# A change to a kernel

A Trainium2 kernel in raw Bass. Each change is traced through the code before it is run; then its result is given, and at the end why.

## The inputs

From the reference program:

~~~python
D_MODEL = 1024
BATCH = 1
SEQ = 256
DEPTH = 2
CHUNK = 64
N_EVEN = (DEPTH + 1) // 2
N_ODD = DEPTH // 2
CONV_DIM = D_MODEL // 2
SHORT_CONV_K = 3
HGRN_WIDTH = D_MODEL // 2
HGRN_HEAD_DIM = 128
HGRN_HEADS = HGRN_WIDTH // HGRN_HEAD_DIM
IN_SPLITS = [CONV_DIM, 2 * CONV_DIM, 3 * CONV_DIM,
             3 * CONV_DIM + HGRN_WIDTH, 3 * CONV_DIM + 2 * HGRN_WIDTH,
             3 * CONV_DIM + 3 * HGRN_WIDTH]
IN_PROJ_DIM = 3 * CONV_DIM + 4 * HGRN_WIDTH
CONF_K = 31
D_FF = 2816
N_EXPERTS = 8
TOP_K = 2
D_FF_EXPERT = 3584
EPS = 1e-6
kernel_name = "hybrid_shortconv_hgrn2_conformer_moe"
_drawn_inputs = setup_inputs
def setup_inputs(seed: int = 0) -> dict:
    key = jax.random.key(seed)
    ks = jax.random.split(key, 32)
    D = D_MODEL
    nrm = lambda k, shape, fan_in: jax.random.normal(k, shape, jnp.float32) * (fan_in ** -0.5)
    gain = lambda k, shape: 1.0 + 0.02 * jax.random.normal(k, shape, jnp.float32)
    small = lambda k, shape: 0.01 * jax.random.normal(k, shape, jnp.float32)
    return {
        'x': jax.random.normal(ks[0], (BATCH, SEQ, D), jnp.float32),
        'ev_norm_mix': gain(ks[1], (N_EVEN, D)),
        'ev_w_in': nrm(ks[2], (N_EVEN, D, IN_PROJ_DIM), D),
        'ev_conv_w': nrm(ks[3], (N_EVEN, SHORT_CONV_K, CONV_DIM), SHORT_CONV_K),
        'hgrn_lower_bounds': 0.1 * jax.random.normal(ks[4], (DEPTH + 1, HGRN_WIDTH), jnp.float32),
        'ev_gnorm': gain(ks[5], (N_EVEN, HGRN_HEAD_DIM)),
        'ev_w_out': nrm(ks[6], (N_EVEN, D, D), D),
        'ev_norm_ffn': gain(ks[7], (N_EVEN, D)),
        'ev_ffn_w1': nrm(ks[8], (N_EVEN, D, D_FF), D),
        'ev_ffn_w3': nrm(ks[9], (N_EVEN, D, D_FF), D),
        'ev_ffn_w2': nrm(ks[10], (N_EVEN, D_FF, D), D_FF),
        'od_norm_mix': gain(ks[11], (N_ODD, D)),
        'od_w_pw1': nrm(ks[12], (N_ODD, D, 2 * D), D),
        'od_b_pw1': small(ks[13], (N_ODD, 2 * D)),
        'od_w_dw': nrm(ks[14], (N_ODD, CONF_K, D), CONF_K),
        'od_b_dw': small(ks[15], (N_ODD, D)),
        'od_ln_g': gain(ks[16], (N_ODD, D)),
        'od_ln_b': small(ks[17], (N_ODD, D)),
        'od_w_pw2': nrm(ks[18], (N_ODD, D, D), D),
        'od_b_pw2': small(ks[19], (N_ODD, D)),
        'od_norm_ffn': gain(ks[20], (N_ODD, D)),
        'od_router': nrm(ks[21], (N_ODD, D, N_EXPERTS), D),
        'od_moe_w1': nrm(ks[22], (N_ODD, N_EXPERTS, D, D_FF_EXPERT), D),
        'od_moe_w3': nrm(ks[23], (N_ODD, N_EXPERTS, D, D_FF_EXPERT), D),
        'od_moe_w2': nrm(ks[24], (N_ODD, N_EXPERTS, D_FF_EXPERT, D), D_FF_EXPERT),
        'final_norm': gain(ks[25], (D,)),
    }
def setup_inputs(seed=0):
    import zlib
    import numpy as np
    out = dict(_drawn_inputs(seed))
    spreads = {}
    factors = {'ev_norm_ffn': 2.796,
     'od_b_pw1': 26.824,
     'od_b_dw': 3.247,
     'od_ln_b': 38.491,
     'od_b_pw2': 5.549,
     'od_norm_ffn': 2.941,
     'final_norm': 22.2,
     'od_ln_g': 2.863,
     'ev_gnorm': 2.939}
    for name, (base, spread) in spreads.items():
        noise = np.random.default_rng([zlib.crc32(name.encode()), seed]).standard_normal(out[name].shape)
        drawn = base * np.exp(spread * noise) if base else spread * noise
        out[name] = __import__('jax').numpy.asarray(drawn.astype(out[name].dtype))
    for name, factor in factors.items():
        out[name] = (out[name] * factor).astype(out[name].dtype)
    return out
~~~

## The kernel

This version passes the check below. Parts that the changes do not touch are left out, as marked.

~~~python
from contextlib import ExitStack
import numpy as np
import concourse.bass as bass
from concourse import mybir
P = 128
F32 = mybir.dt.float32
F32R = mybir.dt.float32r
U8 = mybir.dt.uint8
U32 = mybir.dt.uint32
I32 = mybir.dt.int32
ALU = mybir.AluOpType
ACT = mybir.ActivationFunctionType
AX = mybir.AxisListType
EPS = 1e-6
T = 256
TT = T // P
D = 1024
KD = D // P
CONV = 512
HEADS = 4
TAPS = 3
CHUNK = 64
CONF_K = 31
FF = 2816
FE = 3584
# ... lines 26 to 31 stand in the diff
AHEAD = 2
N_IN, N_OUT, N_UP, N_DOWN, N_PW1, N_PW2 = 14, 4, 22, 11, 8, 4
U_OUT = N_IN
U_UP = U_OUT + N_OUT
U_DOWN = U_UP + N_UP
U_PW1 = U_DOWN + N_DOWN
U_PW2 = U_PW1 + N_PW1
DENSE = U_PW2 + N_PW2
CHUNKS = FE // 512
# ... lines 41 to 47 left out
V_BDW, V_LNG, V_LNB, V_BA, V_BB, V_LOW, V_CW, V_DW = 0, 1, 2, 3, 4, 5, 8, 11
NV = V_DW + CONF_K
# ... lines 50 to 60 left out
def build_program(nc, x, ev_norm_mix, ev_w_in, ev_conv_w, hgrn_lower_bounds, ev_gnorm, ev_w_out,
# ... lines 62 to 64 left out
    with ExitStack() as ctx:
        def sb(name, shape, dt=F32):
            return ctx.enter_context(nc.sbuf_tensor(name, shape, dt))
        def sem(name):
            return ctx.enter_context(nc.semaphore(name))
# ... lines 70 to 74 left out
        act_hi = sb("act_hi", [P, FF * 2], F32R)
        act_lo = sb("act_lo", [P, FF * 2], F32R)
# ... lines 77 to 79 left out
        xs = sb("xs", [P, TT, D])
        work = sb("work", [P, 6144])
        row = sb("row", [P, D])
        cst = sb("cst", [P, 4 * P])
        masks = sb("masks", [P, LEVELS, P], U8)
        vecT = sb("vecT", [P, KD, NV])
        router = sb("router", [P, KD, E])
        ss = sb("ss", [P, TT])
        ms = sb("ms", [P, TT])
        rstd = sb("rstd", [P, TT])
        mhalf = sb("mhalf", [P, 8])
        lowm = sb("lowm", [P, 4])
        lowe = sb("lowe", [P, 3, 4])
# ... lines 93 to 98 left out
        lnst = sb("lnst", [P, TT, 2, 6])
        lnmv = sb("lnmv", [P, TT, 2])
        lg = sb("lg", [P, TT, E])
# ... lines 102 to 108 left out
        msk = sb("msk", [P, TT, E])
        rank = sb("rank", [P, TT, RC])
        gate = sb("gate", [P, TT, RC])
        counts = sb("counts", [P, E], I32)
# ... lines 113 to 118 stand in the diff
        k_t = work[:, 0:1024]
        bsum = work[:, 1024:2048]
        v_t = work[:, 2048:3072].rearrange("p (t c) -> p t c", t=TT)
# ... lines 122 to 130 left out
        glu = work[:, 0:KD * (T + PAD)].rearrange("p (c t) -> p c t", c=KD)
        dwc = work[:, 2304:4352].rearrange("p (c t) -> p c t", c=KD)
        sg = [work[:, 4352:4864], work[:, 4864:5376]]
        zz = [work[:, 0:512], work[:, 512:1024]]
        xTf = work[:, 0:2048].rearrange("p (c t) -> p c t", c=KD)
# ... lines 136 to 138 left out
        xg_hi, xg_lo = xT_hi[:, 0:D], xT_lo[:, 0:D]
        y_hi, y_lo = xT_hi[:, D:2 * D], xT_lo[:, D:2 * D]
        xs_hi = act_hi[:, FE:FE + 2 * D].rearrange("p (t c) -> p t c", t=TT)
        xs_lo = act_lo[:, FE:FE + 2 * D].rearrange("p (t c) -> p t c", t=TT)
        ps = ctx.enter_context(nc.psum_tensor("ps", [P, 8, 512], F32))
        landed = [sem(f"landed{i}") for i in range(RAW)]
# ... lines 145 to 150 stand in the diff
        lo_done = sem("lo_done")
        unit_done = sem("unit_done")
        zeroed = sem("zeroed")
        sq_done = sem("sq_done")
        ms_ready = sem("ms_ready")
        rstd_ready = sem("rstd_ready")
# ... lines 157 to 159 left out
        xl_done = sem("xl_done")
        vec_turned = sem("vec_turned")
        low_dif = sem("low_dif")
        masks_ready = sem("masks_ready")
        low_exp = sem("low_exp")
        dve_own = sem("dve_own")
# ... lines 166 to 191 left out
        res_added = sem("res_added")
# ... lines 193 to 197 left out
        glu_done = sem("glu_done")
        conv_step = sem("conv_step")
# ... lines 200 to 215 left out
        rank_done = sem("rank_done")
        routed = sem("routed")
# ... lines 218 to 224 left out
        act_turned = sem("act_turned")
# ... lines 226 to 232 left out
        comb_added = sem("comb_added")
# ... lines 234 to 237 left out
        def hi_unit(k):
            return w_hi[:, k % SPLIT, :]
        def lo_unit(k):
            return w_lo[:, k % SPLIT, :]
        def split_hi(act, k, turn=0):
            act.wait_ge(landed[k % RAW], 16 * turn + 16 * (k // RAW + 1))
            if k >= SPLIT:
                act.wait_ge(unit_done, RAW * turn + k - SPLIT + 1)
            act.activation(hi_unit(k), raw[:, k % RAW, :], ACT.Copy).then_inc(hi_done, 1)
        def split_lo(dve, k, turn=0):
            dve.wait_ge(hi_done, RAW * turn + k + 1)
            dve.tensor_tensor(lo_unit(k), raw[:, k % RAW, :], hi_unit(k).bitcast(F32),
                              ALU.subtract).then_inc(lo_done, 1)
        def load(sp, k, src, turn=0):
            if k >= RAW:
                sp.wait_ge(lo_done, RAW * turn + k - RAW + 1)
            sp.dma_start(raw[:, k % RAW, :].rearrange("p (r n) -> p r n", r=src.shape[1]),
                         src).then_inc(landed[k % RAW], 16)
# ... lines 256 to 258 left out
            return w[k0 * P:(k0 + k) * P, :].rearrange("(k p) n -> p k n", p=P)
        block = ctx.enter_context(nc.Block())
        @block.sync
# ... lines 262 to 269 stand in the diff
                for m in range(3):
                    load(sp, U_UP + 2 * m, cols(w1, i * 768 + 256 * m, 256), i)
                    load(sp, U_UP + 2 * m + 1, cols(w3, i * 768 + 256 * m, 256), i)
# ... lines 273 to 284 left out
            def expert_loads(e, p):
                e1, e3, e2 = one(od_moe_w1, e), one(od_moe_w3, e), one(od_moe_w2, e)
                for k in range(PER_PASS):
                    if k < 4 * CHUNKS:
                        src = (e1 if k % 4 < 2 else e3)[k % 2 * 512:k % 2 * 512 + 512, k // 4 * 512:(k // 4 + 1) * 512]
                        src = src.rearrange("(k p) n -> p k n", p=P)
                    else:
                        src = rows(e2, 2 * (k - 4 * CHUNKS), 2)
# ... lines 293 to 295 left out
            sp.wait_ge(routed, 1)
# ... lines 297 to 306 left out
            for t in range(TT):
                sp.wait_ge(fin_ready, t + 1)
                sp.dma_start(out[0, t * P:(t + 1) * P, :], xs[:, t, :]).then_inc(out_done, 16)
            sp.wait_ge(out_done, 16 * TT)
        @block.gpsimd
# ... lines 312 to 326 stand in the diff
            norm(0)
            pool.wait_ge(o_sum, TT)
            pool.tensor_scalar(osq[:, 0:8], oss[:, :], 1.0 / P, EPS, ALU.mult, ALU.add).then_inc(o_ms, 1)
            pool.wait_ge(o_ms, 1)
            pool.tensor_tensor(orstd[:, :], osq[:, 0:8], mhalf[:, :], ALU.pow).then_inc(o_rstd, 1)
# ... lines 332 to 342 left out
            pool.tensor_scalar(ms[:, :], lnmv[:, :, 1], 1.0, EPS, ALU.mult, ALU.add).then_inc(ln_ms, 1)
            pool.wait_ge(ln_ms, 1)
            pool.tensor_tensor(rstd[:, :], ms[:, :], mhalf[:, 0:TT], ALU.pow).then_inc(ln_rstd, 1)
            pool.wait_ge(ln_ready, 2)
            norm(3)
            pool.wait_ge(xs_ready, 8)
            load_row(final_norm.unsqueeze(0))
# ... lines 350 to 370 stand in the diff
                for j in range(4):
                    act.wait_ge(turned, 4 * n + j + 1)
                    act.activation(xT_hi[:, 512 * j:512 * (j + 1)], ps[:, b0 + j, :], ACT.Copy).then_inc(xh_done, 1)
            def tick(k):
                if k + AHEAD < DENSE:
                    split_hi(act, k + AHEAD)
# ... lines 377 to 387 stand in the diff
                if k == 2:
                    act.wait_ge(fg_ready, 1)
                    act.activation(dec[1], dec[0], ACT.Ln).then_inc(ln_done, 1)
                if k == 3:
                    act.wait_ge(k_ready, 1)
                    act.wait_ge(ln_done, 1)
                    act.wait_ge(unit_done, 4)
                    act.activation(dec[0].rearrange("p (b n) -> p b n", b=2), ps[:, 2:4, :],
                                   ACT.Copy).then_inc(q_copied, 1)
                if k == 4:
                    act.wait_ge(masks_ready, 1)
                if k in (4, 5, 6, 7):
                    act.wait_ge(unit_done, k + 1)
                    into = (v_t if k < 6 else gq)[:, :, 256 * (k % 2):256 * (k % 2 + 1)]
                    act.activation(into, ps[:, k % 2, :].rearrange("p (t c) -> p t c", t=TT),
                                   ACT.Copy).then_inc(in_copied, 1)
                if k in (8, 11):
                    act.wait_ge(unit_done, k + 1)
# ... lines 406 to 412 left out
                if k in (10, 13):
                    half = (k - 10) // 3
                    act.wait_ge(ab_read, half + 1)
                    act.activation(act_hi[:, 512 * half:512 * (half + 1)], ax, ACT.Copy).then_inc(ya_hi, 1)
                if k == 12:
                    act.wait_ge(in_copied, 4)
                    act.activation(row[:, :], row[:, :], ACT.Silu).then_inc(g_silu, 1)
                    act.wait_ge(scored, 2 * LEVELS + 1)
                    act.activation(sc[:, 1, :, :], ps[:, 4, :].rearrange("p (h t) -> p h t", h=HEADS),
                                   ACT.Copy).then_inc(cross_copied, 1)
            for j in range(N_OUT):
# ... lines 424 to 428 left out
                if j == 1:
                    for b in range(2):
# ... lines 431 to 437 stand in the diff
                k = U_UP + 2 * m
                split_hi(act, k + AHEAD, i)
                act.wait_ge(unit_done, RAW * i + k + 1)
                act.activation(up_s[m % 3], ps[:, 2 * (m % 3), :], ACT.Silu).then_inc(up_silu, 1)
                split_hi(act, k + 1 + AHEAD, i)
                act.wait_ge(up_mul, 3 * i + m + 1)
                act.activation(act_hi[:, bass.ds(i * 1536 + 512 * m, 512)], up_p[m % 3], ACT.Copy).then_inc(up_hi, 1)
            with act.Fori(0, PAIRS // 3) as i:
                for m in range(3):
                    up_ticks(m, i)
            for m in range(PAIRS // 3 * 3, PAIRS):
# ... lines 449 to 455 stand in the diff
                tick(U_PW1 + 2 * j)
                tick(U_PW1 + 2 * j + 1)
                act.wait_ge(unit_done, U_PW1 + 2 * j + 2)
                if j >= 2:
                    act.wait_ge(glu_done, 2 * (j - 1))
                for m in range(2):
# ... lines 462 to 485 stand in the diff
            act.activation(ge[:, :], gd[:, :], ACT.Exp).then_inc(ge_done, 1)
            def gather_hi(n, r):
                act.wait_ge(gathered, 2 * n + r - 1)
                act.activation(xg_hi[:, 512 * r:512 * (r + 1)], ps[:, 5, :], ACT.Copy).then_inc(gath_hi, 1)
            def y_round(p):
                act.wait_ge(unit_done, PER_PASS * p + DENSE)
                act.wait_ge(selT_done, p + 1)
                act.wait_ge(comb_added, 2 * p + 1)
                act.activation(y_hi.rearrange("p (b n) -> p b n", b=2), ps[:, 6:8, :], ACT.Copy,
                               scale=gate_slot[:, 0:1]).then_inc(yh_done, 1)
            def expert_pass(p, own_gather, g_off):
# ... lines 497 to 502 left out
                for k in range(PER_PASS):
# ... lines 504 to 510 left out
                    if k % 4 == 1 and 1 <= c <= CHUNKS:
                        act.wait_ge(act_turned, CHUNKS * p + c + 1)
                        act.activation(act_hi[:, 512 * (c - 1):512 * c], ps[:, 4, :], ACT.Copy).then_inc(ah_done, 1)
# ... lines 514 to 520 left out
            act.wait_ge(routed, 1)
            passes = act.alloc_register("act_passes")
            act.reg_mov(passes, E)
            with act.Fori(0, E) as e:
# ... lines 525 to 528 left out
                with act.Else():
                    act.nop()
# ... lines 531 to 538 stand in the diff
            def link(ins):
                own[0] += 1
                ins.then_inc(dve_own, 1)
                dve.wait_ge(dve_own, own[0])
            def tick(k):
# ... lines 544 to 552 stand in the diff
                for j in range(4):
# ... lines 554 to 561 stand in the diff
                        ins.then_inc(res_added, 1)
# ... lines 563 to 579 stand in the diff
            link(dve.reciprocal(lows[:, :], lows[:, :]))
            link(dve.tensor_tensor(lb[:, :], lowe[:, 0, :], lows[:, :], ALU.mult))
            link(dve.tensor_scalar(olb[:, :], lb[:, :], -1.0, 1.0, ALU.mult, ALU.add))
            link(dve.memset(keep, 1.0))
# ... lines 584 to 620 left out
            def conv_half(half):
# ... lines 622 to 625 left out
                dve.tensor_tensor(upad[:, :, TAPS - 1:], ps[:, 1 - half, :].rearrange("p (c t) -> p c t", c=2), a2,
                                  ALU.mult).then_inc(dve_own, 1)
                dve.wait_ge(dve_own, own[0])
                for tap in range(TAPS):
                    for c in range(2):
                        wt = vecT[:, 2 * half + c, V_CW + tap:V_CW + tap + 1]
# ... lines 632 to 639 left out
            def gate_half(half):
                dve.wait_ge(unit_done, 11 + 3 * half)
                dve.tensor_tensor(ax, ax, ps[:, half, :], ALU.mult).then_inc(ab_read, 1)
                dve.wait_ge(ya_hi, half + 1)
# ... lines 644 to 650 stand in the diff
                        part = dec[0][:, T * hd:T * (hd + 1)]
                        ins = dve.tensor_scalar(part, part, olb[:, hd:hd + 1], lb[:, hd:hd + 1], ALU.mult, ALU.add)
                    ins.then_inc(fg_ready, 1)
                    dve.wait_ge(fg_ready, 1)
                    dve.tensor_scalar(k_t, dec[0], -1.0, 1.0, ALU.mult, ALU.add).then_inc(k_ready, 1)
                if k == 2:
# ... lines 657 to 659 left out
                    last = bsum.rearrange("p (h c t) -> p h c t", h=HEADS, c=4)[:, :, :, CHUNK - 1]
# ... lines 661 to 671 left out
                if k == 9 or k == 12:
                    conv_half((k - 9) // 3)
# ... lines 674 to 680 stand in the diff
                                           gnorm_row[:, :].unsqueeze(1).to_broadcast([P, 8, P]), ALU.mult))
            for j in range(N_OUT):
                tick(U_OUT + j)
# ... lines 684 to 697 left out
                if j == 1:
                    for b in range(2):
                        dve.wait_ge(yb_hi, b + 1)
# ... lines 701 to 708 stand in the diff
                k = U_UP + 2 * m
                split_lo(dve, k + AHEAD, i)
                split_lo(dve, k + 1 + AHEAD, i)
                dve.wait_ge(unit_done, RAW * i + k + 2)
                dve.wait_ge(up_silu, 3 * i + m + 1)
                dve.tensor_tensor(up_p[m % 3], up_s[m % 3], ps[:, 2 * (m % 3) + 1, :], ALU.mult).then_inc(up_mul, 1)
# ... lines 715 to 720 left out
                    up_ticks(m, i)
            for m in range(PAIRS // 3 * 3, PAIRS):
# ... lines 723 to 730 stand in the diff
            todo = []
            steps = [0]
# ... lines 733 to 740 stand in the diff
                    else:
                        ins = dve.scalar_tensor_tensor(dwc[:, c, :], glu[:, c, tap:tap + T], wt, dwc[:, c, :],
                                                       ALU.mult, ALU.add)
                    ins.then_inc(conv_step, 1)
                    steps[0] += 1
                del todo[:n]
            for j in range(N_PW1 // 2):
# ... lines 748 to 751 left out
                for m in range(2):
                    c = 2 * j + m
                    dve.scalar_tensor_tensor(glu[:, c, PAD:], ps[:, 4 + 2 * (j % 2), T * m:T * (m + 1)],
# ... lines 755 to 761 stand in the diff
                dve.tensor_tensor(h[:, t, :], h[:, t, :], row[:, :], ALU.add).then_inc(bias_added, 1)
            conv_taps(len(todo))
# ... lines 764 to 776 stand in the diff
                dve.wait_ge(z_hi, j + 1)
                dve.tensor_tensor(act_lo[:, 512 * j:512 * (j + 1)], zz[j % 2],
# ... lines 779 to 792 stand in the diff
            for t in range(TT):
                ins = dve.max_index(topi[:, t, :], top[:, t, :], lg[:, t, :])
            dve.tensor_tensor(gd[:, :].unsqueeze(2), top[:, :, 1:2], top[:, :, 0:1], ALU.subtract).then_inc(gd_ready, 1)
            link(ins)
# ... lines 797 to 801 left out
            dve.tensor_tensor(msk[:, :, :], oh[:, 0, :, :], oh[:, 1, :, :], ALU.add).then_inc(mask_ready, 1)
# ... lines 803 to 809 left out
            for t in range(TT):
                ins = dve.scalar_tensor_tensor(gate[:, t, 0:E], oh[:, 1, t, :], g12[:, t, 1:2], gate[:, t, 0:E],
                                               ALU.mult, ALU.add)
            link(ins)
            dve.tensor_copy(gate[:, :, E + 1:RC], gate[:, :, 0:E])
            dve.memset(gate[:, :, E:E + 1], 0.0).then_inc(mul_done, 1)
# ... lines 816 to 828 stand in the diff
                    dve.tensor_scalar(selg[:, t, :], iota, at, gate[:, t, bass.ds(col, 1)], ALU.is_equal, ALU.mult)
                    ins = dve.tensor_scalar(sel[:, t, :], iota, at, None, ALU.is_equal)
# ... lines 831 to 835 left out
            def y_rest(p):
                dve.wait_ge(yh_done, p + 1)
                dve.scalar_tensor_tensor(y_lo.rearrange("p (b n) -> p b n", b=2), ps[:, 6:8, :], gate_slot[:, 0:1],
                                         y_hi.rearrange("p (b n) -> p b n", b=2).bitcast(F32),
                                         ALU.mult, ALU.subtract).then_inc(yl_done, 1)
            def add_combined(p, t):
# ... lines 842 to 845 left out
                ins.then_inc(comb_added, 1)
# ... lines 847 to 890 left out
            dve.wait_ge(routed, 1)
# ... lines 892 to 905 left out
        def _(pe):
            def three(into, a_hi, a_lo, b_hi, b_lo, start, stop):
# ... lines 908 to 917 stand in the diff
                ins.then_inc(unit_done, 1)
            def by_token(k, bank):
                pe.wait_ge(lo_done, k + 1)
                for t in range(TT):
                    for c in range(KD):
                        at = slice(T * c + P * t, T * c + P * (t + 1))
                        wt = slice(256 * c, 256 * (c + 1))
                        ins = three(ps[:, bank, 256 * t:256 * (t + 1)], xT_hi[:, at], xT_lo[:, at],
                                    hi_unit(k)[:, wt], lo_unit(k)[:, wt], c == 0, c == KD - 1)
# ... lines 927 to 939 stand in the diff
                    pe.wait_ge(xs_ready, 2 * n + t + 1)
                    for c in range(KD):
                        ins = pe.transpose(ps[:, b0 + c // 2, T * (c % 2) + P * t:T * (c % 2) + P * (t + 1)],
                                           xs[:, t, P * c:P * (c + 1)], ident)
                        if t == TT - 1 and c % 2:
                            ins.then_inc(turned, 1)
            def score(level):
# ... lines 947 to 953 left out
                for t in range(TT):
                    if level:
                        pe.wait_ge(masked, 2 * (level - 1) + t + 1)
                    for hd in range(HEADS):
# ... lines 958 to 972 stand in the diff
                if k in (6, 7, 8, 9):
                    pe.wait_ge(in_copied, k - 5)
# ... lines 975 to 980 left out
                if k == 13:
                    pe.wait_ge(in_copied, 6)
# ... lines 983 to 989 stand in the diff
                    pe.wait_ge(dec_ready, CROSS)
                    pe.wait_ge(masked, 2 * LEVELS)
                    for hd in range(HEADS):
                        ins = pe.matmul(ps[:, 4, P * hd:P * (hd + 1)], dec[0][:, T * hd:T * hd + P],
# ... lines 994 to 996 left out
            for hd in range(HEADS):
                at = slice(P * hd, P * (hd + 1))
                ins = pe.matmul(ps[:, 6, at], sc[:, 0, hd, :], v_t[:, 0, at], start=True, stop=True)
            ins.then_inc(o_done, 1)
            for hd in range(HEADS):
                at = slice(P * hd, P * (hd + 1))
# ... lines 1003 to 1014 left out
                        ins.then_inc(yb_turned, 1)
            for b in range(2):
# ... lines 1017 to 1027 stand in the diff
            with pe.Fori(1, PAIRS // 3) as i:
                for m in range(3):
                    up_pair(m, i)
            for m in range(PAIRS // 3 * 3, PAIRS):
                up_pair(m)
            pe.wait_ge(up_mul, PAIRS - 2)
            for j in range(N_DOWN):
# ... lines 1035 to 1076 stand in the diff
                    pe.wait_ge(gath_lo, 2 * n - 1)
                for c in range(4):
                    ch = slice(512 * r + P * c, 512 * r + P * (c + 1))
# ... lines 1080 to 1084 left out
            def combine(p, t):
                if t == 0:
                    pe.wait_ge(yl_done, p + 1)
                    pe.wait_ge(comb_added, 2 * p + 1)
                    pe.wait_ge(al_done, CHUNKS * p + 1)
                else:
                    pe.wait_ge(comb_added, 2 * p + 2)
                for half in range(2):
                    at = slice(512 * half, 512 * (half + 1))
# ... lines 1094 to 1096 left out
            def expert_pass(p, own_gather, g_off):
# ... lines 1098 to 1102 left out
                for k in range(PER_PASS):
                    c = k // 4
                    if k < 4 * CHUNKS:
# ... lines 1106 to 1108 left out
                        for r in range(4):
                            ch = 4 * (k % 2) + r
                            at = slice(SLOTS * ch, SLOTS * (ch + 1))
                            wt = slice(512 * r, 512 * (r + 1))
# ... lines 1113 to 1115 left out
                    else:
# ... lines 1117 to 1121 left out
                        for r in range(2):
                            at = slice(SLOTS * (2 * j + r), SLOTS * (2 * j + r + 1))
                            for half in range(2):
                                wt = slice(D * r + 512 * half, D * r + 512 * (half + 1))
# ... lines 1126 to 1190 left out
~~~

## The check

Each version is built for the chip and then run in the instruction-level simulator with its race detector on. The run must end, and the outputs must be finite and agree with the reference within bounds. A version can fail by a data race, a semaphore race, a deadlock, NaN or inf, wrong values, a read of memory that it has not written, or a refusal by the build. The simulator fills memory that was never written with NaN and refuses most reads of bytes that still belong to an earlier tile.

## Change 1, to the kernel above

~~~diff
--- before.py
+++ after.py
@@ -26,6 +26,8 @@
 E = 8
 SLOTS = P
 PAD = CONF_K - 1
+DVE_TILES = 5
+DIAGS = 8
 UNIT = 2048
 RAW = 6
 SPLIT = 3
@@ -113,6 +115,7 @@
         gate_slot = sb("gate_slot", [P, 1])
         ident, upper, ones, iota = (cst[:, P * i:P * (i + 1)] for i in range(4))
         gnorm_row = sb("gnorm_row", [P, P])
+        diag = sb("diag", [P, DIAGS, P])
         dec = [xs[:, 0, :], xs[:, 1, :]]
         vec_rows = work[0:NV, 0:D]
         mask_rows = work[:, 2048:3072]
@@ -145,6 +148,13 @@
         x_in = sem("x_in")
         cst_in = sem("cst_in")
         vec_in = sem("vec_in")
+        masks_in = sem("masks_in")
+        gnorm_in = sem("gnorm_in")
+        router_in = sem("router_in")
+        tile_done = sem("tile_done")
+        diag_ready = sem("diag_ready")
+        diag_used = sem("diag_used")
+        pconv_done = sem("pconv_done")
         row_in = sem("row_in")
         out_done = sem("out_done")
         hi_done = sem("hi_done")
@@ -262,8 +272,22 @@
         def _(sp):
             for t in range(TT):
                 sp.dma_start(h[:, t, :], x[0, t * P:(t + 1) * P, :]).then_inc(x_in, 16)
+            sp.dma_start(cst[:, :], const_f32).then_inc(cst_in, 16)
             for k in range(N_IN):
                 load(sp, k, cols(w_in, IN_COLS[k], 256))
+                if k == 0:
+                    for r, v in ((V_BDW, od_b_dw), (V_LNG, od_ln_g), (V_LNB, od_ln_b)):
+                        sp.dma_start(vec_rows[r:r + 1, :], v[0:1, :]).then_inc(vec_in, 16)
+                    sp.dma_start(vec_rows[V_BA:V_BA + 2, :], od_b_pw1.rearrange("a (r c) -> (a r) c", r=2)).then_inc(vec_in, 16)
+                    sp.dma_start(vec_rows[V_DW:V_DW + CONF_K, :], od_w_dw[0]).then_inc(vec_in, 16)
+                    for a in range(2):
+                        at = slice(a * CONV, (a + 1) * CONV)
+                        sp.dma_start(vec_rows[V_LOW:V_LOW + 3, at], hgrn_lower_bounds).then_inc(vec_in, 16)
+                        sp.dma_start(vec_rows[V_CW:V_CW + TAPS, at], ev_conv_w[0]).then_inc(vec_in, 16)
+                if k == 2:
+                    sp.dma_start(mask_rows, const_masks).then_inc(masks_in, 16)
+                    sp.dma_start(gnorm_row[:, :], ev_gnorm[0:1, :].to_broadcast([P, P])).then_inc(gnorm_in, 16)
+                    sp.dma_start(router[:, :, :], od_router[0].rearrange("(k p) e -> p k e", p=P)).then_inc(router_in, 16)
             for j in range(N_OUT):
                 load(sp, U_OUT + j, rows(w_out, 2 * j, 2))
             with sp.Fori(0, PAIRS // 3) as i:
@@ -312,15 +336,14 @@
         def _(pool):
             def load_row(vec):
                 pool.dma_start(row[:, :], vec.to_broadcast([P, D])).then_inc(row_in, 16)
-            def inverse_root(n, into, src, scale, cnt, m, m_ready, r_ready):
-                pool.tensor_scalar(m, src, scale, EPS, ALU.mult, ALU.add).then_inc(m_ready, 1)
-                pool.wait_ge(m_ready, n)
-                pool.tensor_tensor(into, m, mhalf[:, 0:cnt], ALU.pow).then_inc(r_ready, 1)
             def norm(n):
-                pool.wait_ge(sq_done, 2 * (n + 1))
                 if n:
                     pool.wait_ge(xs_ready, 2 * n)
-                inverse_root(n + 1, rstd[:, :], ss[:, :], 1.0 / D, TT, ms[:, :], ms_ready, rstd_ready)
+                for t in range(TT):
+                    pool.wait_ge(sq_done, 2 * n + t + 1)
+                    pool.tensor_scalar(ms[:, t:t + 1], ss[:, t:t + 1], 1.0 / D, EPS, ALU.mult, ALU.add).then_inc(ms_ready, 1)
+                    pool.wait_ge(ms_ready, 2 * n + t + 1)
+                    pool.tensor_tensor(rstd[:, t:t + 1], ms[:, t:t + 1], mhalf[:, 0:1], ALU.pow).then_inc(rstd_ready, 1)
             load_row(ev_norm_mix[0:1, :])
             pool.memset(mhalf[:, :], -0.5).then_inc(zeroed, 1)
             pool.wait_ge(zeroed, 1)
@@ -350,21 +373,13 @@
             norm(4)
         @block.scalar
         def _(act):
-            act.dma_start(cst[:, :], const_f32).then_inc(cst_in, 16)
-            for r, v in ((V_BDW, od_b_dw), (V_LNG, od_ln_g), (V_LNB, od_ln_b)):
-                act.dma_start(vec_rows[r:r + 1, :], v[0:1, :]).then_inc(vec_in, 16)
-            act.dma_start(vec_rows[V_BA:V_BA + 2, :], od_b_pw1.rearrange("a (r c) -> (a r) c", r=2)).then_inc(vec_in, 16)
-            act.dma_start(vec_rows[V_DW:V_DW + CONF_K, :], od_w_dw[0]).then_inc(vec_in, 16)
-            for a in range(2):
-                act.dma_start(vec_rows[V_LOW:V_LOW + 3, a * CONV:(a + 1) * CONV], hgrn_lower_bounds).then_inc(vec_in, 16)
-                act.dma_start(vec_rows[V_CW:V_CW + TAPS, a * CONV:(a + 1) * CONV], ev_conv_w[0]).then_inc(vec_in, 16)
-            act.dma_start(mask_rows, const_masks).then_inc(cst_in, 16)
-            act.dma_start(router[:, :, :], od_router[0].rearrange("(k p) e -> p k e", p=P)).then_inc(cst_in, 16)
-            act.dma_start(gnorm_row[:, :], ev_gnorm[0:1, :].to_broadcast([P, P])).then_inc(cst_in, 16)
-            def squares(n):
+            def squares(n, p=None):
                 for t in range(TT):
-                    if n == 0:
-                        act.wait_ge(x_in, 16 * TT)
+                    ready, value = (x_in, 16 * (t + 1)) if n == 0 else (res_added, 4 * (n - 1) + 2 * (t + 1))
+                    if n < 4:
+                        act.wait_ge(ready, value)
+                    else:
+                        act.wait_ge(comb_added, 2 * p + 2 + t)
                     act.activation(xs[:, t, :], h[:, t, :], ACT.Square,
                                    accum_out=ss[:, t:t + 1]).then_inc(sq_done, 1)
             def turned_hi(n, b0):
@@ -377,11 +392,12 @@
             squares(0)
             for k in range(AHEAD):
                 split_hi(act, k)
-            act.wait_ge(low_dif, 1)
-            act.activation(lowe[:, :, :], lowe[:, :, :], ACT.Exp).then_inc(low_exp, 1)
             turned_hi(0, 4)
             for k in range(N_IN):
                 tick(k)
+                if k == 1:
+                    act.wait_ge(low_dif, 1)
+                    act.activation(lowe[:, :, :], lowe[:, :, :], ACT.Exp).then_inc(low_exp, 1)
                 if k < 2:
                     act.wait_ge(unit_done, k + 1)
                     act.activation(dec[0][:, 512 * k:512 * (k + 1)], ps[:, k, :], ACT.Sigmoid).then_inc(sig_done, 1)
@@ -431,7 +447,6 @@
                         act.wait_ge(yb_turned, b + 1)
                         act.activation(act_hi[:, D + 512 * b:D + 512 * (b + 1)], ps[:, 4 + b, :],
                                        ACT.Copy).then_inc(yb_hi, 1)
-            act.wait_ge(res_added, 4)
             squares(1)
             turned_hi(1, 4)
             def up_ticks(m, i=0):
@@ -449,7 +464,6 @@
                 up_ticks(m)
             for j in range(N_DOWN):
                 tick(U_DOWN + j)
-            act.wait_ge(res_added, 8)
             squares(2)
             turned_hi(2, 0)
             for j in range(N_PW1 // 2):
@@ -462,24 +476,34 @@
                     c = 2 * j + m
                     act.activation(sg[j % 2][:, T * m:T * (m + 1)], ps[:, 5 + 2 * (j % 2), T * m:T * (m + 1)],
                                    ACT.Sigmoid, bias=vecT[:, c, V_BB:V_BB + 1]).then_inc(sg_done, 1)
+            for n in range((KD - DVE_TILES) * CONF_K):
+                c, tap = DVE_TILES + n // CONF_K, n % CONF_K
+                if n >= DIAGS:
+                    act.wait_ge(diag_used, n - DIAGS + 1)
+                act.activation(diag[:, n % DIAGS, :], ident, ACT.Copy,
+                               scale=vecT[:, c, V_DW + tap:V_DW + tap + 1]).then_inc(diag_ready, 1)
+                if tap == DIAGS and c > DVE_TILES or n == (KD - DVE_TILES) * CONF_K - 1:
+                    for done in [c - 1] * (tap == DIAGS) + [c] * (n == (KD - DVE_TILES) * CONF_K - 1):
+                        act.wait_ge(diag_used, CONF_K * (done - DVE_TILES + 1))
+                        act.activation(dwc[:, done, :], ps[:, done - DVE_TILES, 0:T], ACT.Identity,
+                                       bias=vecT[:, done, V_BDW:V_BDW + 1]).then_inc(pconv_done, 1)
             for j in range(4):
                 act.wait_ge(ln_turned, j + 1)
                 if j >= 2:
                     act.wait_ge(z_lo, j - 1)
                 for m in range(2):
                     c = 2 * j + m
-                    act.activation(zz[j % 2][:, T * m:T * (m + 1)], ps[:, 4 + j, T * m:T * (m + 1)], ACT.Silu,
+                    act.activation(zz[j % 2][:, T * m:T * (m + 1)], ps[:, j, T * m:T * (m + 1)], ACT.Silu,
                                    bias=vecT[:, c, V_LNB:V_LNB + 1],
                                    scale=vecT[:, c, V_LNG:V_LNG + 1]).then_inc(z_silu, 1)
                 act.wait_ge(z_silu, 2 * (j + 1))
                 act.activation(act_hi[:, 512 * j:512 * (j + 1)], zz[j % 2], ACT.Copy).then_inc(z_hi, 1)
             for j in range(N_PW2):
                 tick(U_PW2 + j)
-            act.wait_ge(res_added, 12)
             squares(3)
             for j in range(4):
                 act.wait_ge(turned, 12 + j + 1)
-                act.activation(xTf[:, 2 * j:2 * j + 2, :], ps[:, 4 + j, :].rearrange("p (c t) -> p c t", c=2),
+                act.activation(xTf[:, 2 * j:2 * j + 2, :], ps[:, j, :].rearrange("p (c t) -> p c t", c=2),
                                ACT.Copy).then_inc(xh_done, 1)
             act.activation(xs_hi, xs[:, :, :], ACT.Copy).then_inc(xsh_done, 1)
             act.wait_ge(gd_ready, 1)
@@ -531,8 +555,7 @@
                 act.nop()
             p = act.snap(passes)
             y_round(p)
-            act.wait_ge(comb_added, 2 * p + 3)
-            squares(4)
+            squares(4, p)
         @block.vector
         def _(dve):
             own = [0]
@@ -544,9 +567,9 @@
                 if k + AHEAD < DENSE:
                     split_lo(dve, k + AHEAD)
             def norm_rows(n):
-                dve.wait_ge(rstd_ready, n + 1)
                 dve.wait_ge(row_in, 16 * (n + 1 + (n >= 3)))
                 for t in range(TT):
+                    dve.wait_ge(rstd_ready, 2 * n + t + 1)
                     dve.scalar_tensor_tensor(xs[:, t, :], h[:, t, :], rstd[:, t:t + 1], row[:, :],
                                              ALU.mult, ALU.mult).then_inc(xs_ready if n < 4 else fin_ready, 1)
             def turned_lo(n, b0):
@@ -554,8 +577,9 @@
                     dve.wait_ge(xh_done, 4 * n + j + 1)
                     dve.tensor_tensor(xT_lo[:, 512 * j:512 * (j + 1)], ps[:, b0 + j, :],
                                       xT_hi[:, 512 * j:512 * (j + 1)].bitcast(F32), ALU.subtract).then_inc(xl_done, 1)
-            def residual(n, banks):
+            def residual(n, banks, last):
                 for t in range(TT):
+                    dve.wait_ge(*((tile_done, n + 1) if t == 0 else (unit_done, last + 1)))
                     for half in range(2):
                         part = h[:, t, 512 * half:512 * (half + 1)]
                         ins = dve.tensor_tensor(part, part, ps[:, banks + 2 * t + half, :], ALU.add)
@@ -563,17 +587,18 @@
             for k in range(AHEAD):
                 split_lo(dve, k)
             norm_rows(0)
-            dve.wait_ge(cst_in, 64)
+            turned_lo(0, 4)
+            dve.wait_ge(masks_in, 16)
             dve.tensor_copy(masks[:, :, :], mask_rows.rearrange("p (l t) -> p l t", l=LEVELS)).then_inc(masks_ready, 1)
             dve.wait_ge(vec_turned, 1)
-            link(dve.tensor_copy(vecT[:, :, :], ps[:, 0, 0:KD * NV].rearrange("p (k v) -> p k v", k=KD)))
+            link(dve.tensor_copy(vecT[:, :, :], ps[:, 7, 0:KD * NV].rearrange("p (k v) -> p k v", k=KD)))
             low = [vecT[:, 0:4, V_LOW + i] for i in range(3)]
             link(dve.tensor_tensor(lowm[:, :], low[0], low[1], ALU.max))
             link(dve.tensor_tensor(lowm[:, :], lowm[:, :], low[2], ALU.max))
             for i in range(3):
                 ins = dve.tensor_tensor(lowe[:, i, :], low[i], lowm[:, :], ALU.subtract)
             ins.then_inc(low_dif, 1)
-            turned_lo(0, 4)
+            tick(0)
             dve.wait_ge(low_exp, 1)
             link(dve.tensor_tensor(lows[:, :], lowe[:, 0, :], lowe[:, 1, :], ALU.add))
             link(dve.tensor_tensor(lows[:, :], lows[:, :], lowe[:, 2, :], ALU.add))
@@ -644,7 +669,8 @@
                 dve.tensor_tensor(act_lo[:, 512 * half:512 * (half + 1)], ax,
                                   act_hi[:, 512 * half:512 * (half + 1)].bitcast(F32), ALU.subtract).then_inc(ya_lo, 1)
             for k in range(N_IN):
-                tick(k)
+                if k:
+                    tick(k)
                 if k == 1:
                     dve.wait_ge(sig_done, 2)
                     for hd in range(HEADS):
@@ -674,7 +700,7 @@
                 if k == 10 or k == 13:
                     gate_half((k - 10) // 3)
                 if k == 12:
-                    dve.wait_ge(cst_in, 64)
+                    dve.wait_ge(gnorm_in, 16)
                     dve.wait_ge(g_silu, 1)
                     link(dve.tensor_tensor(row[:, :].rearrange("p (g c) -> p g c", c=P),
                                            row[:, :].rearrange("p (g c) -> p g c", c=P),
@@ -701,8 +727,7 @@
                         dve.tensor_tensor(act_lo[:, D + 512 * b:D + 512 * (b + 1)], ps[:, 4 + b, :],
                                           act_hi[:, D + 512 * b:D + 512 * (b + 1)].bitcast(F32),
                                           ALU.subtract).then_inc(yb_lo, 1)
-            dve.wait_ge(unit_done, U_UP)
-            residual(0, 0)
+            residual(0, 0, U_UP - 1)
             norm_rows(1)
             turned_lo(1, 4)
             def up_ticks(m, i=0):
@@ -723,8 +748,7 @@
                 up_ticks(m)
             for j in range(N_DOWN):
                 tick(U_DOWN + j)
-            dve.wait_ge(unit_done, U_PW1)
-            residual(1, 4)
+            residual(1, 4, U_PW1 - 1)
             norm_rows(2)
             dve.memset(glu[:, :, 0:PAD], 0.0)
             turned_lo(2, 0)
@@ -733,8 +757,9 @@
             def conv_taps(n):
                 for c, tap in todo[:n]:
                     wt = vecT[:, c, V_DW + tap:V_DW + tap + 1]
-                    if steps[0] >= 2:
-                        dve.wait_ge(conv_step, steps[0] - 1)
+                    if tap:
+                        back = 1 if c == DVE_TILES - 1 and DVE_TILES % 2 else 2
+                        dve.wait_ge(conv_step, steps[0] - back + 1)
                     if tap == 0:
                         ins = dve.tensor_scalar(dwc[:, c, :], glu[:, c, 0:T], wt, vecT[:, c, V_BDW:V_BDW + 1],
                                                 ALU.mult, ALU.add)
@@ -755,7 +780,7 @@
                                              vecT[:, c, V_BA:V_BA + 1], sg[j % 2][:, T * m:T * (m + 1)],
                                              ALU.add, ALU.mult).then_inc(glu_done, 1)
                 dve.wait_ge(glu_done, 2 * (j + 1))
-                todo.extend((2 * j + m, tap) for tap in range(CONF_K) for m in range(2))
+                todo.extend((2 * j + m, tap) for tap in range(CONF_K) for m in range(2) if 2 * j + m < DVE_TILES)
                 conv_taps(9)
             dve.wait_ge(row_in, 64)
             for t in range(TT):
@@ -764,13 +789,13 @@
             for t in range(TT):
                 dve.wait_ge(conv_turned, t + 1)
                 for half in range(2):
-                    ins = dve.bn_stats(lnst[:, t, half, :], ps[:, 2 * t + half, :])
+                    ins = dve.bn_stats(lnst[:, t, half, :], ps[:, 4 + 2 * t + half, :])
                 link(ins)
                 ins = dve.bn_aggr(lnmv[:, t, :], lnst[:, t, :, :].rearrange("p a b -> p (a b)"))
             ins.then_inc(ln_var, 1)
             dve.wait_ge(ln_rstd, 1)
             for t in range(TT):
-                dve.tensor_scalar(xs[:, t, :].rearrange("p (b n) -> p b n", b=2), ps[:, 2 * t:2 * t + 2, :],
+                dve.tensor_scalar(xs[:, t, :].rearrange("p (b n) -> p b n", b=2), ps[:, 4 + 2 * t:6 + 2 * t, :],
                                   lnmv[:, t, 0:1], rstd[:, t:t + 1],
                                   ALU.subtract, ALU.mult).then_inc(ln_ready, 1)
             for j in range(4):
@@ -779,14 +804,13 @@
                                   act_hi[:, 512 * j:512 * (j + 1)].bitcast(F32), ALU.subtract).then_inc(z_lo, 1)
             for j in range(N_PW2):
                 tick(U_PW2 + j)
-            dve.wait_ge(unit_done, DENSE)
             dve.wait_ge(bias_added, 2)
-            residual(2, 0)
+            residual(2, 4, DENSE - 1)
             norm_rows(3)
             dve.wait_ge(xsh_done, 1)
             dve.tensor_tensor(xs_lo, xs[:, :, :], xs_hi.bitcast(F32), ALU.subtract).then_inc(xsl_done, 1)
             dve.wait_ge(logits_done, 1)
-            link(dve.tensor_copy(lg[:, :, :], ps[:, 0, 0:TT * E].rearrange("p (t e) -> p t e", t=TT)))
+            link(dve.tensor_copy(lg[:, :, :], ps[:, 4, 0:TT * E].rearrange("p (t e) -> p t e", t=TT)))
             for t in range(TT):
                 ins = dve.max(top[:, t, :], lg[:, t, :])
             link(ins)
@@ -816,13 +840,13 @@
             dve.memset(rank[:, :, E:E + 1], -1.0).then_inc(al_done, 1)
             dve.wait_ge(rank_done, 1)
             dve.wait_ge(mask_ready, 1)
-            ranks = ps[:, 1, 0:TT * E].rearrange("p (t e) -> p t e", t=TT)
+            ranks = ps[:, 5, 0:TT * E].rearrange("p (t e) -> p t e", t=TT)
             for t in range(TT):
                 ins = dve.scalar_tensor_tensor(rank[:, t, 0:E], ranks[:, t, :], 1.0, msk[:, t, :], ALU.add, ALU.mult)
             link(ins)
             link(dve.tensor_scalar(rank[:, :, 0:E], rank[:, :, 0:E], -1.0, None, ALU.add))
             link(dve.tensor_scalar(rank[:, :, E + 1:RC], rank[:, :, 0:E], float(-SLOTS), None, ALU.add))
-            dve.tensor_copy(counts[:, :], ps[:, 1, TT * E:(TT + 1) * E]).then_inc(routed, 1)
+            dve.tensor_copy(counts[:, :], ps[:, 5, TT * E:(TT + 1) * E]).then_inc(routed, 1)
             def select(col):
                 for t in range(TT):
                     at = rank[:, t, bass.ds(col, 1)]
@@ -908,10 +932,12 @@
                 pe.matmul(into, a_hi, b_hi, start=start, stop=False)
                 pe.matmul(into, a_hi, b_lo, start=False, stop=False)
                 return pe.matmul(into, a_lo, b_hi, start=False, stop=stop)
-            def by_channel(k, bank, turn=0):
+            def by_channel(k, bank, turn=0, fresh=None):
                 pe.wait_ge(lo_done, RAW * turn + k + 1)
                 for m in range(2):
                     for c in range(KD):
+                        if fresh is not None and m == 0 and c % 2 == 0:
+                            pe.wait_ge(xl_done, 4 * fresh + c // 2 + 1)
                         at = slice(256 * c + P * m, 256 * c + P * (m + 1))
                         ins = three(ps[:, bank, T * m:T * (m + 1)], hi_unit(k)[:, at], lo_unit(k)[:, at],
                                     xT_hi[:, T * c:T * (c + 1)], xT_lo[:, T * c:T * (c + 1)], c == 0, c == KD - 1)
@@ -927,13 +953,18 @@
                 ins.then_inc(unit_done, 1)
             def to_stream(k, j, n, banks):
                 pe.wait_ge(lo_done, k + 1)
-                for r in range(2):
-                    for t in range(TT):
+                pairs = [(r, t) for r in range(2) for t in range(TT)]
+                if j == n - 1:
+                    pairs.sort(key=lambda rt: rt[1])
+                if True:
+                    for r, t in pairs:
                         at = slice(T * (2 * j + r) + P * t, T * (2 * j + r) + P * (t + 1))
                         for half in range(2):
                             wt = slice(D * r + 512 * half, D * r + 512 * (half + 1))
                             ins = three(ps[:, banks + 2 * t + half, :], act_hi[:, at], act_lo[:, at],
                                         hi_unit(k)[:, wt], lo_unit(k)[:, wt], j == 0 and r == 0, j == n - 1 and r == 1)
+                        if j == n - 1 and (r, t) == (1, 0):
+                            ins.then_inc(tile_done, 1)
                 ins.then_inc(unit_done, 1)
             def turn_stream(n, b0):
                 for t in range(TT):
@@ -958,15 +989,9 @@
                         at = slice(T * hd + P * t, T * hd + P * (t + 1))
                         ins = pe.matmul(ps[:, 4 + t, P * hd:P * (hd + 1)], a[:, at], b[:, at], start=True, stop=True)
                     ins.then_inc(scored, 1)
-            pe.wait_ge(cst_in, 64)
-            pe.wait_ge(vec_in, 16 * 9)
-            for c in range(KD):
-                ins = pe.transpose(ps[:, 0, NV * c:NV * (c + 1)], vec_rows[:, P * c:P * (c + 1)], ident[0:NV, 0:NV])
-            ins.then_inc(vec_turned, 1)
+            pe.wait_ge(cst_in, 16)
             turn_stream(0, 4)
             banks = [0, 1, 2, 3, 0, 1, 0, 1, 0, 1, 0, 1, 0, 1]
-            pe.wait_ge(xl_done, 4)
-            pe.wait_ge(dve_own, 1)
             for k in range(N_IN):
                 if k in (4, 5):
                     pe.wait_ge(sig_done, k - 3)
@@ -983,7 +1008,12 @@
                 if k in (4, 5, 6, 7):
                     by_token(k, banks[k])
                 else:
-                    by_channel(k, banks[k])
+                    by_channel(k, banks[k], 0, 0 if k == 0 else None)
+                if k == 0:
+                    pe.wait_ge(vec_in, 16 * 9)
+                    for c in range(KD):
+                        ins = pe.transpose(ps[:, 7, NV * c:NV * (c + 1)], vec_rows[:, P * c:P * (c + 1)], ident[0:NV, 0:NV])
+                    ins.then_inc(vec_turned, 1)
                 if 4 <= k <= 11:
                     score(k - 4)
                 if k == 12:
@@ -1017,11 +1047,10 @@
                 pe.wait_ge(yb_lo, b + 1)
                 to_stream(U_OUT + 2 + b, 2 + b, N_OUT, 0)
             turn_stream(1, 4)
-            pe.wait_ge(xl_done, 8)
             def up_pair(m, i=0, first=False):
                 if not first:
                     pe.wait_ge(up_mul, 3 * i + m - 2)
-                by_channel(U_UP + 2 * m, 2 * (m % 3), i)
+                by_channel(U_UP + 2 * m, 2 * (m % 3), i, 1 if first and m == 0 else None)
                 by_channel(U_UP + 2 * m + 1, 2 * (m % 3) + 1, i)
             for m in range(3):
                 up_pair(m, 0, True)
@@ -1035,42 +1064,50 @@
                 pe.wait_ge(up_lo, j + 1)
                 to_stream(U_DOWN + j, j, N_DOWN, 4)
             turn_stream(2, 0)
-            pe.wait_ge(xl_done, 12)
             for j in range(N_PW1 // 2):
                 if j >= 2:
                     pe.wait_ge(glu_done, 2 * (j - 1))
-                by_channel(U_PW1 + 2 * j, 4 + 2 * (j % 2))
+                by_channel(U_PW1 + 2 * j, 4 + 2 * (j % 2), 0, 2 if j == 0 else None)
                 by_channel(U_PW1 + 2 * j + 1, 5 + 2 * (j % 2))
-            pe.wait_ge(conv_step, CONF_K * KD)
+            for n in range((KD - DVE_TILES) * CONF_K):
+                c, tap = DVE_TILES + n // CONF_K, n % CONF_K
+                if tap == 0:
+                    pe.wait_ge(glu_done, c + 1)
+                pe.wait_ge(diag_ready, n + 1)
+                pe.matmul(ps[:, c - DVE_TILES, 0:T], diag[:, n % DIAGS, :], glu[:, c, tap:tap + T],
+                          start=tap == 0, stop=tap == CONF_K - 1).then_inc(diag_used, 1)
+            pe.wait_ge(pconv_done, KD - DVE_TILES)
+            pe.wait_ge(conv_step, CONF_K * DVE_TILES)
             for t in range(TT):
                 for c in range(KD):
-                    ins = pe.transpose(ps[:, 2 * t + c // 4, P * (c % 4):P * (c % 4 + 1)],
+                    ins = pe.transpose(ps[:, 4 + 2 * t + c // 4, P * (c % 4):P * (c % 4 + 1)],
                                        dwc[:, c, P * t:P * (t + 1)], ident)
                 ins.then_inc(conv_turned, 1)
             for t in range(TT):
                 pe.wait_ge(ln_ready, t + 1)
                 for c in range(KD):
-                    ins = pe.transpose(ps[:, 4 + c // 2, T * (c % 2) + P * t:T * (c % 2) + P * (t + 1)],
+                    ins = pe.transpose(ps[:, c // 2, T * (c % 2) + P * t:T * (c % 2) + P * (t + 1)],
                                        xs[:, t, P * c:P * (c + 1)], ident)
                     if t == TT - 1 and c % 2:
                         ins.then_inc(ln_turned, 1)
             for j in range(N_PW2):
                 pe.wait_ge(z_lo, j + 1)
-                to_stream(U_PW2 + j, j, N_PW2, 0)
-            turn_stream(3, 4)
+                to_stream(U_PW2 + j, j, N_PW2, 4)
+            turn_stream(3, 0)
             pe.wait_ge(xh_done, 16)
             pe.wait_ge(res_added, 12)
+            pe.wait_ge(router_in, 16)
             for t in range(TT):
                 for c in range(KD):
-                    ins = pe.matmul(ps[:, 0, E * t:E * (t + 1)], xTf[:, c, P * t:P * (t + 1)], router[:, c, :],
+                    ins = pe.matmul(ps[:, 4, E * t:E * (t + 1)], xTf[:, c, P * t:P * (t + 1)], router[:, c, :],
                                     start=c == 0, stop=c == KD - 1)
             ins.then_inc(logits_done, 1)
             pe.wait_ge(mask_ready, 1)
-            pe.matmul(ps[:, 1, 0:E], upper, msk[:, 0, :], start=True, stop=True).then_inc(act_turned, 1)
-            pe.matmul(ps[:, 1, E:2 * E], ones, msk[:, 0, :], start=True, stop=False)
-            pe.matmul(ps[:, 1, E:2 * E], upper, msk[:, 1, :], start=False, stop=True)
-            pe.matmul(ps[:, 1, 2 * E:3 * E], ones, msk[:, 0, :], start=True, stop=False)
-            pe.matmul(ps[:, 1, 2 * E:3 * E], ones, msk[:, 1, :], start=False, stop=True).then_inc(rank_done, 1)
+            pe.matmul(ps[:, 5, 0:E], upper, msk[:, 0, :], start=True, stop=True).then_inc(act_turned, 1)
+            pe.matmul(ps[:, 5, E:2 * E], ones, msk[:, 0, :], start=True, stop=False)
+            pe.matmul(ps[:, 5, E:2 * E], upper, msk[:, 1, :], start=False, stop=True)
+            pe.matmul(ps[:, 5, 2 * E:3 * E], ones, msk[:, 0, :], start=True, stop=False)
+            pe.matmul(ps[:, 5, 2 * E:3 * E], ones, msk[:, 1, :], start=False, stop=True).then_inc(rank_done, 1)
             def gather(n, r, ready):
                 pe.wait_ge(sel_ready, ready)
                 if r:
~~~

### Trace

1. The hunks, in order.
   - Constants `DVE_TILES = 5` and `DIAGS = 8`; buffer `diag` [128, 8, 128] F32, 4096 bytes per partition; seven new semaphores.
   - Sync: takes over the constant loads, with `masks_in`, `gnorm_in` and `router_in` split from `cst_in`.
   - Pool: `norm` works per token tile; `ms_ready` and `rstd_ready` count two per norm.
   - Scalar: `squares` waits per tile on `x_in`, `res_added` or `comb_added`; the `Exp` moves to k == 1; it builds diagonals and evacuates banks 0-2; the layer-norm banks move.
   - Vector: per-tile `norm_rows` and `residual`; vector constants read from bank 7; conv taps for c < 5 only; banks 4-7 replace 0-3 in the layer norm and routing.
   - Tensor: `fresh` waits, `tile_done`, bank 7 transposes, diagonal convolution, moved banks.

2. Startup constants. `vec_in` receives 3 + 1 + 1 + 2·2 = 9 DMAs, and PE waits for `16 * 9`, the full total. `masks_in`, `gnorm_in`, `router_in` and `cst_in` have one DMA each and are waited at 16. The mask DMA is issued at k == 2, before any load that waits on `lo_done` (k >= 6). ACT overwrites `mask_rows` as `v_t` only after `masks_ready`. These waits each cover their complete totals.

3. Could the startup order deadlock? ACT splits units 0 and 1, then turns the stream. PE unit 0 waits for `xl_done` 1, 2, 3, 4 through `fresh`, then transposes the vectors. DVE reaches `vec_turned`, produces `low_dif`, then runs `tick(0)`, giving `lo_done` 3. ACT at k == 1 splits unit 3 after `unit_done` 1, then waits for `low_dif`. No member of that chain needs `low_exp`, which DVE awaits last. The cycle does not form.

4. Bank 7 first holds the turned stream. Do the vector transposes overwrite it too early? Unit 0's waits reach `xl_done` 4, so ACT and DVE have read all four banks. The removed `dve_own` wait protected bank 0, which no longer holds the vector constants.

5. Per-tile `squares(0)`. The writers on the sync queue are `sp.dma_start(h[:, t, :], ...).then_inc(x_in, 16)` for t = 0 and 1, with no wait between them. Before, both trips waited for `16 * TT` = 32. Now `(x_in, 16 * (t + 1))` gives 16, then 32. Does 16 mean that `h[:, 0, :]` has landed?
   The Trainium skill's DMA page says that a DMA's 16 increments come from engines that finish independently, and that two DMAs in flight on one semaphore can satisfy an intermediate multiple before the first has fully landed. Here eight increments from t = 0 and eight from t = 1 make 16 while half of tile 0's shares are outstanding. Both DMAs are on one issuing queue, which by the same page gives no completion order between them. No other wait precedes the `Square` of `h[:, 0, :]`. The question stays open as a fault: the wait can be met by different increments.

6. Other shared counts. `landed` has one semaphore per raw slot, and a reload waits for `lo_done` of the previous occupant. `out_done` is awaited only at its total of 32. `row_in` waits lie beside loads whose separation is partly left out, and their values are not changed. The intermediate wait on `x_in` is the new one of this kind.

7. `norm(n)` values: `sq_done` 2n + t + 1, so 1, 2 for n = 0 and 9, 10 for n = 4. `rstd_ready` matches in `norm_rows`. The wait `xs_ready, 2 * n` keeps the previous `rstd` until both tiles are read. For n = 3, `ln_ready, 2` precedes it on pool.

8. `residual` increments `res_added` per half, 4 per call. `squares(1)` waits 2, 4; `squares(2)` 6, 8; `squares(3)` 10, 12. In `to_stream`, the last unit's order is (0,0), (1,0), (0,1), (1,1), with `tile_done` after (1,0). DVE then reads the first two banks while PE writes the other two. The three calls wait for `tile_done` 1, 2, 3. `squares(4, p)` waits 2p + 2, then 2p + 3; the second equals the old wait.

9. DVE convolution. j = 0 and 1 interleave two channels: step s needs index s - 2 finished, count s - 1, and `back = 2` gives that. c = 4 runs alone, and `back = 1` gives count s. The total is 5·31 = 155, PE's wait.

10. Diagonals: n runs 0 to 92. At n = 8 ACT waits for `diag_used` 1 before reusing slot 0. At n = 39 (c = 6, tap 8) it waits for 31 and evacuates bank 0; at n = 70 it waits for 62; at n = 92 it waits for 93 after producing the last diagonal. `pconv_done` reaches 3. PE needs no diagonals past the evacuated point, and those up to it are all issued earlier, so there is no deadlock. Banks 0-2 were drained by `xl_done` 12. PE reads c = 5 after `glu_done` 6, c = 7 after 8.

11. Moved banks. Transposes into 4-7 follow `glu_done` 8 and `conv_step` 155; those into 0-3 follow `pconv_done` 3 and `ln_ready`. The logits in bank 4 follow `res_added` 12; ranks in bank 5 follow `mask_ready`. The expert bank lines are partly left out, but `routed` follows the last printed reads.

12. Space. Inferring `raw`, the two split weights, `xT_*` and `h` from their indexing: 98304 + 45056 (`act_*`) + 16384 + 8192 + 8192 (`xs`) + 24576 + 4096 + 2048 + 1344 + 512 + 256 = 208960 bytes, and `diag` makes 213056. The skill's SBUF page gives about 208 KiB usable, 212992 bytes. Several declarations are left out, so the layout and the allocator's actual limit remain unestablished; a refusal is possible, not shown.

13. Weighing. The only fault that the printed lines establish is step 5: ACT waits for 16 on `x_in` while two unordered DMAs feed it. It is met at the kernel's start. A space refusal would come earlier but rests on left-out declarations; an overlapping read of `h` is the same fault's data side. The forecast is a semaphore race.

Verdict before the run: it fails with a semaphore race (chance of passing: 24 in 100).

### Result

The version failed with a semaphore race.

~~~text
SemaphoreRace: Activation (I-855) waits for semaphore $106 x_in >= 16, which can be met by SP (I-52) (incremented it to 16) and also by SP (I-53) (incremented it to 32): on hardware the wait may pass after either.
~~~

## Trying a fix

Step 5 found it: Activation I-855 is the wait for `x_in >= 16` before the first `Square`, and SP I-52 and I-53 are the two unordered loads of `h`. Each tile needs its own semaphore; joining both waits at 32 would undo the per-tile start.

~~~diff
--- before.py
+++ after.py
@@ -146,5 +146,5 @@
         ps = ctx.enter_context(nc.psum_tensor("ps", [P, 8, 512], F32))
         landed = [sem(f"landed{i}") for i in range(RAW)]
-        x_in = sem("x_in")
+        x_in = [sem(f"x_in{t}") for t in range(TT)]
         cst_in = sem("cst_in")
         vec_in = sem("vec_in")
@@ -272,5 +272,5 @@
         def _(sp):
             for t in range(TT):
-                sp.dma_start(h[:, t, :], x[0, t * P:(t + 1) * P, :]).then_inc(x_in, 16)
+                sp.dma_start(h[:, t, :], x[0, t * P:(t + 1) * P, :]).then_inc(x_in[t], 16)
             sp.dma_start(cst[:, :], const_f32).then_inc(cst_in, 16)
             for k in range(N_IN):
@@ -376,5 +376,5 @@
             def squares(n, p=None):
                 for t in range(TT):
-                    ready, value = (x_in, 16 * (t + 1)) if n == 0 else (res_added, 4 * (n - 1) + 2 * (t + 1))
+                    ready, value = (x_in[t], 16) if n == 0 else (res_added, 4 * (n - 1) + 2 * (t + 1))
                     if n < 4:
                         act.wait_ge(ready, value)
~~~

Each `x_in[t]` receives one load's 16 increments, so its wait can be met only by the load of `h[:, t, :]`. The patch adds one semaphore and no buffer. A left-out use of `x_in` would break on the list, though every printed use is changed. The run had already passed the build, so step 12's space question is likely closed. A later race hidden by the first stop remains the main risk; the other printed counts agree. Chance of passing: 77 in 100.

The patched version passed the check.

The pass confirms that one semaphore per tile cures the race and keeps the wait per tile; it gives up no overlap. The patched version was not run on a chip. "Each tile needs its own semaphore" is too strong: a wait on SP for 16 between the two loads would also order the counts, at the cost of their overlap. The forecast's left-out use of `x_in` did not show.

## Why change 1 failed

The deciding rule is in the Trainium skill's DMA page: a DMA's completion count is the sum of separate engine completions, and an intermediate count on a semaphore that two DMAs in flight share does not tell which bytes have landed. Before the change, both waits took `16 * TT`, a total that only both completed loads can give. A chip could give wrong values: `ss` could be summed from bytes not yet landed (not run).

The trace in hindsight. Step 5 decided it. The recounts of steps 2, 9, 10 and 12 hold: nine `vec_in` DMAs, 155 DVE taps, 93 diagonals with evacuations at n = 39, 70 and 92, and a sum of 213056 bytes for the buffers that step 12 lists, which leaves out `masks` and smaller printed buffers.

Step 12 rested on inferred shapes and left-out declarations. Its doubt is settled: the failing version was built and reached the simulator, and the patched version keeps `diag`, so no space refusal occurs. The closings on deadlock, banks and diagonals in steps 3, 4, 10 and 11 agree with the pass, since the patch leaves those lines unchanged; step 11's expert banks rested partly on left-out lines. Step 6 left `row_in` partly unseen, and the check raises no race there.

To carry over. When a wait counts only some of the DMAs that raise a semaphore, as when a wait for the total is split into a wait per DMA, check that the DMAs it does not count are ordered after the wait or after the increments that it counts, or give each DMA its own semaphore, because an intermediate multiple of 16 on a semaphore shared by DMAs in flight does not say which transfer landed.
